# A change to a kernel

A Trainium2 kernel in raw Bass. Each change is traced through the code before it is run; then its result is given, and at the end why.

## The inputs

From the reference program:

~~~python
D_MODEL = 1024
BATCH = 1
SEQ = 1024
DEPTH = 2
CHUNK = 64
QBLOCK = 128
ROPE_THETA = 10000.0
EPS = 1e-6
MLA_HEADS = 8
MLA_Q_LORA = 384
MLA_KV_LORA = 256
MLA_NOPE = 64
MLA_ROPE = 32
MLA_V = 64
DSA_HEADS = 8
DSA_HEAD_DIM = 64
DSA_IDX_HEADS = 4
DSA_IDX_DIM = 64
DSA_TOPK_MAX = 256
SWA_HEADS = 8
SWA_KV_HEADS = 2
SWA_HEAD_DIM = 64
SWA_WINDOW = 128
SWA_WINDOW_CHUNKS = SWA_WINDOW // CHUNK
N_BRANCHES = 3
D_FF = 2048
CONV_WIDTH = 3
IN_SPLITS = (
    MLA_Q_LORA, MLA_KV_LORA, MLA_ROPE,
    DSA_HEADS * DSA_HEAD_DIM, DSA_HEAD_DIM, DSA_HEAD_DIM,
    DSA_IDX_HEADS * DSA_IDX_DIM, DSA_IDX_DIM, DSA_IDX_HEADS,
    SWA_HEADS * SWA_HEAD_DIM, SWA_KV_HEADS * SWA_HEAD_DIM, SWA_KV_HEADS * SWA_HEAD_DIM,
    N_BRANCHES * D_MODEL,
)
IN_WIDTH = sum(IN_SPLITS)
kernel_name = "hybrid_mla_dsa_swa_convffn_encoder"
_drawn_inputs = setup_inputs
def setup_inputs(seed: int = 0) -> dict:
    key = jax.random.key(seed)
    ks = jax.random.split(key, 24)
    L, D = DEPTH, D_MODEL
    def w(k, shape, fan_in):
        return jax.random.normal(k, shape, jnp.float32) * (fan_in ** -0.5)
    def gain(k, shape):
        return 1.0 + 0.05 * jax.random.normal(k, shape, jnp.float32)
    return {
        "x": jax.random.normal(ks[0], (BATCH, SEQ, D), jnp.float32),
        "attn_norm": gain(ks[1], (L, D)),
        "w_in": w(ks[2], (L, D, IN_WIDTH), D),
        "b_gate": 0.1 * jax.random.normal(ks[3], (L, N_BRANCHES * D), jnp.float32),
        "mla_q_norm": gain(ks[4], (L, MLA_Q_LORA)),
        "mla_w_uq": w(ks[5], (L, MLA_Q_LORA, MLA_HEADS * (MLA_NOPE + MLA_ROPE)), MLA_Q_LORA),
        "mla_kv_norm": gain(ks[6], (L, MLA_KV_LORA)),
        "mla_w_ukv": w(ks[7], (L, MLA_KV_LORA, MLA_HEADS * (MLA_NOPE + MLA_V)), MLA_KV_LORA),
        "swa_sinks": 0.5 * jax.random.normal(ks[8], (L, SWA_HEADS), jnp.float32),
        "w_branch_mla": w(ks[9], (L, MLA_HEADS * MLA_V, D), MLA_HEADS * MLA_V),
        "w_branch_dsa": w(ks[10], (L, DSA_HEADS * DSA_HEAD_DIM, D), DSA_HEADS * DSA_HEAD_DIM),
        "w_branch_swa": w(ks[11], (L, SWA_HEADS * SWA_HEAD_DIM, D), SWA_HEADS * SWA_HEAD_DIM),
        "w_out": w(ks[12], (L, D, D), D),
        "ffn_norm": gain(ks[13], (L, D)),
        "w_up": w(ks[14], (L, D, D_FF), D),
        "w_gate": w(ks[15], (L, D, D_FF), D),
        "conv_w": w(ks[16], (L, CONV_WIDTH, D_FF), CONV_WIDTH),
        "conv_b": 0.1 * jax.random.normal(ks[17], (L, D_FF), jnp.float32),
        "w_down": w(ks[18], (L, D_FF, D), D_FF),
        "final_norm": gain(ks[19], (D,)),
    }
def setup_inputs(seed=0):
    import zlib
    import numpy as np
    out = dict(_drawn_inputs(seed))
    spreads = {}
    factors = {'b_gate': 6.681, 'mla_q_norm': 8.0, 'mla_kv_norm': 7.002, 'swa_sinks': 8.0}
    for name, (base, spread) in spreads.items():
        noise = np.random.default_rng([zlib.crc32(name.encode()), seed]).standard_normal(out[name].shape)
        drawn = base * np.exp(spread * noise) if base else spread * noise
        out[name] = __import__('jax').numpy.asarray(drawn.astype(out[name].dtype))
    for name, factor in factors.items():
        out[name] = (out[name] * factor).astype(out[name].dtype)
    return out
~~~

## The kernel

This version passes the check below. Parts that the changes do not touch are left out, as marked.

~~~python
from contextlib import ExitStack
import concourse.bass as bass
from concourse import mybir
import numpy as np
F32 = mybir.dt.float32
F32R = mybir.dt.float32r
BF16 = mybir.dt.bfloat16
ALU = mybir.AluOpType
ACT = mybir.ActivationFunctionType
AX = mybir.AxisListType
P = 128
D = 1024
T = 1024
HALF = 512
DEPTH = 2
KD = D // P
NB = T // P
CHUNK = 64
FF = 2048
NF = FF // P
FG = 8
GROUPS = NF // FG
HEADS = 8
PAIRS = HEADS // 2
# ... lines 25 to 36 left out
MISC_ROPE, MISC_IW, MISC_V = 0, 32, 64
# ... lines 38 to 44 left out
NW = W_FFN + GROUPS * (2 * FG + KD)
# ... lines 46 to 53 left out
assert NW % 2 == 0 and ND % 2 == 0
S_AN, S_FN, S_BG, S_QN, S_KVN, S_CW, S_CB = 0, 8, 16, 40, 43, 45, 93
NS = S_CB + NF
IDX_BLOCKS = range(TOPK // P, NB)
# ... lines 58 to 66 stand in the diff
    with ExitStack() as ctx:
        def sem(name):
            return ctx.enter_context(nc.semaphore(name))
        def small(name, shape, dt=F32):
            return ctx.enter_context(nc.sbuf_tensor(name, shape, dt))
        ident = small("ident", [P, P])
        ones = small("ones", [P, P])
        masks_all = small("masks_all", [2, P + 2 * 256 + P], BF16)
        selr, masks = masks_all[:, 0:P], masks_all[:, P:]
        sm = small("sm", [P, NS])
# ... lines 77 to 83 stand in the diff
        def put(name, shape, dt, off):
            assert base + off + 4 * int(np.prod(shape[1:])) <= nc.sbuf_usable_end, name
            return nc.alloc_sbuf_tensor_at(name, shape, dt, offset=base + off)
        K = 1024
        TB = 0
        RING = TB + 16448
        RX = RING + 24 * K
        RH = RX + 32 * K
        RG = RH + 64 * K
# ... lines 93 to 107 left out
        xt = put("xt", [P, KD, T], F32, RX)
        bias = put("bias", [P, boff(NB)], F32, RX)
# ... lines 110 to 116 stand in the diff
        mlo = put("mlo", [P, KD, T], F32R, RH + 32 * K)
        chi = put("chi", [P, CQ, T], F32R, RH)
        craw = put("craw", [P, CQ, T], F32, RH + 12 * K)
        clo = put("clo", [P, CQ, T], F32R, RH + 12 * K)
        khi = put("khi", [P, CKV, T], F32R, RH + 24 * K)
        kraw = put("kraw", [P, CKV, T], F32, RH + 32 * K)
# ... lines 123 to 132 stand in the diff
        vraw = put("vraw", [P, T], F32, RH + 54 * K)
        csq = put("csq", [P, T], F32, RH + 54 * K)
        csum = put("csum", [P, T], F32, RH + 58 * K)
# ... lines 136 to 141 left out
        ohi = put("ohi", [P, PAIRS, T], F32R, RG + 32 * K)
        olo = put("olo", [P, PAIRS, T], F32R, RG + 48 * K)
# ... lines 144 to 148 left out
        dps = ctx.enter_context(nc.psum_tensor("dps", [P, 2, T], F32))
        tps = ctx.enter_context(nc.psum_tensor("tps", [P, T], F32))
        ops = ctx.enter_context(nc.psum_tensor("ops", [P, T], F32))
# ... lines 152 to 178 left out
        v_turned = sem("v_turned")
# ... lines 180 to 191 left out
        v_set = sem("v_set")
        v_done = sem("v_done")
        q_roped = sem("q_roped")
        logits = sem("logits")
        max_done = sem("max_done")
        exp_done = sem("exp_done")
# ... lines 198 to 206 stand in the diff
        merged = sem("merged")
        sum_high = sem("sum_high")
# ... lines 209 to 228 left out
        ffn_gelu = sem("ffn_gelu")
        ffn_high = sem("ffn_high")
# ... lines 231 to 247 stand in the diff
            eng.sem_inc(passed, 1)
        block = ctx.enter_context(nc.Block())
        @block.gpsimd
        def _(pool):
            total = DEPTH * NW
# ... lines 253 to 269 left out
        def _(sp):
# ... lines 271 to 278 left out
            def rotated(dst, src, s):
                for r in range(4):
                    o = r ^ 1
                    sp.dma_start(dst[32 * r:32 * r + 32], src[32 * o:32 * o + 32]).then_inc(s, 16)
            def queries(L, br, j, tile):
# ... lines 284 to 290 stand in the diff
                        if br == SWA:
                            sp.wait_ge(tile_free, L * ND + D_SWA + n + 1)
# ... lines 293 to 295 left out
            with sp.Fori(0, DEPTH) as L:
# ... lines 297 to 323 left out
                queries(L, SWA, 0, SQ_)
                with sp.Fori(1, PAIRS) as j:
# ... lines 326 to 339 stand in the diff
                queries(L, DSA, 0, DQ)
                with sp.Fori(1, PAIRS) as j:
# ... lines 342 to 348 stand in the diff
                    k = 2 * b + u
                    sp.wait_ge(out_scaled, k + 1)
# ... lines 351 to 355 left out
        def _(pe):
            pe.sem_inc(w_used, 1)
            def dense(w, u, wcol, kt, hi, lo, free, slot, ready=None, landed=True):
# ... lines 359 to 361 left out
                first = True
                for k in range(kt):
# ... lines 364 to 366 left out
                    for a, b in ((wh, hi), (wh, lo), (wl, hi)):
                        for h in range(2):
                            mm = pe.matmul(dps[:, slot, h * HALF:(h + 1) * HALF], a,
# ... lines 370 to 374 left out
                            first = False
# ... lines 376 to 378 left out
            def statistics(count, src, ps, waited):
                pe.wait_ge(waited[0], waited[1])
                for h in range(2):
                    mm = pe.matmul(ps[:, h * HALF:(h + 1) * HALF], ones[:], src[:, h * HALF:(h + 1) * HALF],
                                   start=True, stop=True)
# ... lines 384 to 457 stand in the diff
                        for e in range(2):
                            n = 2 * u + e
                            dense(L * NW + w0 + 2 * i + u, u, lambda k, e=e: slice((e * PAIRS + k) * P, (e * PAIRS + k + 1) * P),
                                  PAIRS, ohi, olo, L * ND + d0 + 4 * i + n + 1, n % 2, landed=(e == 0))
            pe.wait_ge(const_in, 48)
            pe.wait_ge(const_set, 3)
            with pe.Fori(0, DEPTH) as L:
# ... lines 465 to 478 left out
                for b in IDX_BLOCKS:
                    for h in range(4):
# ... lines 481 to 483 left out
                        nk = (b + 1) * P
                        for c in range(0, nk, HALF):
                            e = min(c + HALF, nk)
                            mm = pe.matmul(ips[s % 2][:, c:e], iq[r, h // 2, b * P:(b + 1) * P], iq[r, 2, c:e],
# ... lines 488 to 495 left out
                pe.wait_ge(v_done, 6 * L + 1)
                wait_apart(pe, k_roped, 2 * L + 1)
                halves = (slice(0, 64), slice(64, P))
# ... lines 499 to 505 stand in the diff
                wait_apart(pe, lat_low, 5 * (L + 1))
                with pe.Fori(0, PAIRS) as j:
                    w, d = wb + W_MLAP + 2 * j, db + D_MLAP + 4 * j
                    dense(w, 0, lambda k: slice(k * 256, k * 256 + P), CQ, chi, clo, d + 1, 0)
                    dense(w, 0, lambda k: slice(k * 256 + P, k * 256 + 2 * P), CQ, chi, clo, d + 2, 1, landed=False)
# ... lines 511 to 533 stand in the diff
                with pe.Fori(1, KD // 2) as i:
                    for u in range(2):
                        dense(wb + W_OUT + 2 * i + u, u, eighth, KD, mhi, mlo, db + D_OUT + 2 * i + u + 1, u)
                statistics(stat_done, xsum, tps, (summed, KD + 3 * KD * L + KD))
# ... lines 538 to 550 left out
        def _(act_):
# ... lines 552 to 554 left out
            def norm(L, q, g0):
                norm_scale(q, None)
                act_.wait_ge(small_in, 32 * (L + 1))
                for k in range(KD):
                    act_.wait_ge(scaled, KD * q + k + 1)
                    act_.activation(hhi[:, k, :], tt[:, k % 2, :], ACT.Copy, scale=sm[:, g0 + k:g0 + k + 1]).then_inc(norm_high, 1)
# ... lines 561 to 587 stand in the diff
                if k >= 2:
                    act_.wait_ge(summed, k - 1)
                squares(None, k, k % 2, k)
            with act_.Fori(0, DEPTH) as L:
# ... lines 592 to 600 left out
                for s in range(4 * NIDX):
                    nk = (IDX_BLOCKS[s // 4] + 1) * P
# ... lines 603 to 607 left out
                with act_.Fori(0, 3 * KD // 2) as i:
                    for u in range(2):
                        act_.wait_ge(tile_done, db + GATE + 2 * i + u + 1)
                        act_.wait_ge(stored[u], 16 * (NPROJ // 2) * L + 16 * (GATE // 2) + 16 * i + 16)
                        act_.activation(stage[:, u, :], dps[:, u, :], ACT.Sigmoid,
                                        bias=sm[:, bass.ds(S_BG + 2 * i + u, 1)]).then_inc(tile_free, 1)
# ... lines 614 to 628 left out
                with act_.Fori(0, PAIRS) as j:
                    d = db + D_MLAP + 4 * j
                    for h, q in enumerate((qb, qm1)):
                        act_.wait_ge(tile_done, d + h + 1)
                        act_.activation(q[0:64, :], dps[0:64, h, :], ACT.Copy, scale=MLA_SCALE).then_inc(mq_nope, 1)
                    act_.wait_ge(tile_done, d + 3)
                    act_.activation(kb[0:64, :], dps[0:64, 0, :], ACT.Copy).then_inc(mk_nope, 1)
# ... lines 636 to 642 stand in the diff
                    attention(L, DSA, j)
                for k in range(KD):
                    act_.wait_ge(merged, 2 + 2 * KD * (L + 1))
                    act_.activation(mhi[:, k, :], acc[:, k, :], ACT.Copy).then_inc(sum_high, 1)
# ... lines 647 to 656 left out
                with act_.Fori(0, GROUPS) as g:
                    dg = db + D_FFN + g * (2 * FG + KD)
                    wait_apart(act_, summed, KD + 3 * KD * L + KD + KD * g)
                    with act_.Fori(0, FG) as f:
# ... lines 661 to 664 left out
                        act_.activation(conv[:], dps[:, 0, :], ACT.Identity,
                                        bias=sm[:, bass.ds(S_CB + FG * g + f, 1)],
                                        scale=sm[:, bass.ds(S_CW + 2 * NF + FG * g + f, 1)]).then_inc(tile_free, 1)
# ... lines 668 to 675 left out
            for k in range(KD):
                act_.wait_ge(scaled, KD * 2 * DEPTH + k + 1)
                if k >= 2:
                    act_.wait_ge(out_saved[k % 2], 16 * (k // 2))
                act_.activation(stage[:, k % 2, :], tt[:, k % 2, :], ACT.Copy, scale=fn[:, k:k + 1]).then_inc(out_scaled, 1)
# ... lines 681 to 690 stand in the diff
            dve.tensor_copy(masks_all[:], mask32[:]).then_inc(const_set, 1)
            def rstd(q):
                dve.wait_ge(root_done, q + 1)
                dve.reciprocal(rt[:], rt[:]).then_inc(rstd_done, 1)
# ... lines 695 to 710 left out
            def add_square(n, slot):
                dve.wait_ge(squared, n + 1)
                if not (isinstance(n, int) and n == 0):
# ... lines 714 to 768 stand in the diff
                for t, tab in ((1, sinT), (0, cosT)):
                    dve.scalar_tensor_tensor(qs[:, t, :], qs[:, t, :], HEAD_SCALE, tab[:], ALU.mult,
                                             ALU.mult).then_inc(rope_mul, 1)
                dve.wait_ge(rope_mul, m + 2)
                dve.tensor_tensor(qb[:], qs[:, 0, :], qs[:, 1, :], ALU.add).then_inc(q_roped, 1)
            def rope_at(L, br):
                return L * 26 + 6 + (0 if br == SWA else 10) + 2
            def rope_keys(L, br, n):
                dve.wait_ge(k_in, 80 * (n + 1))
                dve.tensor_tensor(tmpo[:], tmpo[:], sinT[:], ALU.mult).then_inc(rope_mul, 1)
# ... lines 779 to 790 stand in the diff
                        n = 2 * i + u
# ... lines 792 to 805 left out
            with dve.Fori(0, DEPTH) as L:
# ... lines 807 to 810 left out
                for t in range(3):
                    dve.tensor_tensor(iqr[:, t, :], iqr[:, t, :], sinT[:], ALU.mult).then_inc(rope_mul, 1)
                    dve.tensor_tensor(iq[:, t, :], iq[:, t, :], cosT[:], ALU.mult).then_inc(rope_mul, 1)
# ... lines 814 to 820 stand in the diff
                s = 0
                for n, b in enumerate(IDX_BLOCKS):
                    nk = (b + 1) * P
# ... lines 824 to 845 left out
                first = boff(IDX_BLOCKS[0])
                dve.tensor_scalar(bias[:, first:boff(NB)], bias[:, first:boff(NB)], TAKEN, HIDDEN, ALU.not_equal,
                                  ALU.mult).then_inc(bias_done, 1)
                dve.memset(bias[:, 0:first], 0.0).then_inc(bias_done, 1)
                dve.wait_ge(bias_done, 4 * L + 2)
                for b in range(IDX_BLOCKS[0]):
                    dve.memset(bias[0:64, boff(b + 1) - CHUNK:boff(b + 1)], HIDDEN).then_inc(bias_done, 1)
# ... lines 853 to 868 stand in the diff
                merge(L, SWA, D_SWA)
                dve.wait_ge(tile_done, db + D_MLAP)
                for c, (raw, hi, lo, kt, g0, k0) in enumerate(((craw, chi, clo, CQ, S_QN, 0),
# ... lines 872 to 898 left out
                with dve.Fori(0, PAIRS) as j:
                    d = db + D_MLAP + 4 * j
                    for h, q in enumerate((qb, qm1)):
# ... lines 902 to 904 left out
                        dve.scalar_tensor_tensor(q[64:96, :], dps[64:96, h, :], MLA_SCALE, ropeM[64:96, :], ALU.mult,
                                                 ALU.mult).then_inc(mq_mul, 1)
                        dve.wait_ge(mq_mul, n + 1)
                        dve.scalar_tensor_tensor(rope_t[64:96, :], dps[96:128, h, :], MLA_SCALE, ropeM[96:128, :],
                                                 ALU.mult, ALU.mult).then_inc(tile_free, 1)
# ... lines 910 to 920 stand in the diff
                merge(L, DSA, D_DSA)
                for k in range(KD):
                    dve.wait_ge(sum_high, KD * L + k + 1)
                    dve.tensor_tensor(mlo[:, k, :], acc[:, k, :], mhi[:, k, :].bitcast(F32),
                                      ALU.subtract).then_inc(sum_low, 1)
# ... lines 926 to 968 left out
def _layout(inp):
    f = {k: np.ascontiguousarray(np.asarray(v, dtype=np.float32)) for k, v in inp.items()}
    arange = np.arange
    seg, at = {}, 0
# ... lines 973 to 978 left out
    cols = [seg["iq"], seg["ik"], seg["ik"], seg["kr"], seg["iw"], pad(28), seg["dv"], *twin(seg["sq"]), seg["sk"],
            seg["sv"], seg["cq"], seg["ckv"], seg["dk"], seg["dk"], *twin(seg["dq"]), seg["g"]]
    cols = np.concatenate(cols)
# ... lines 982 to 998 left out
        qcols = np.concatenate([np.concatenate([h * 96 + arange(96), h * 96 + swap]) for h in range(HEADS)])
# ... lines 1000 to 1005 left out
        wall.append(np.stack([padded(tq), padded(tkv)], axis=1).reshape(2 * PAIRS, P, 1024))
# ... lines 1007 to 1016 left out
    col = lambda a: a.reshape(-1, P).T
# ... lines 1018 to 1036 left out
    masks = np.zeros((2, 2 * 256 + P), np.float32)
    for first in range(2):
# ... lines 1039 to 1051 left out
def kernel(**inputs):
# ... lines 1053 to 1056 left out
    for name, a in _layout(inputs).items():
        arrays[f"in_{name}"] = a
        args.append(nc.dram_tensor(f"in_{name}", a.shape, mybir.dt.from_np(a.dtype), kind="ExternalInput").ap())
    args.append(nc.dram_tensor("out_t", (KD, P, T), F32, kind="ExternalOutput").ap())
# ... lines 1061 to 1064 left out
~~~

## The check

Each version is built for the chip and then run in the instruction-level simulator with its race detector on. The run must end, and the outputs must be finite and agree with the reference within bounds. A version can fail by a data race, a semaphore race, a deadlock, NaN or inf, wrong values, a read of memory that it has not written, or a refusal by the build. The simulator fills memory that was never written with NaN and refuses most reads of bytes that still belong to an earlier tile.

## Change 1, to the kernel above

~~~diff
--- before.py
+++ after.py
@@ -58,9 +58,14 @@
 NIDX = len(IDX_BLOCKS)
 SWA, MLA, DSA = 0, 1, 2
 GATE_OF = (2, 0, 1)
-UNITS = 2 * NB
+PIECES = 2 * NB
+TOGETHER = {SWA: ((0, 1, 2, 3), (4, 5, 6, 7)), MLA: ((7,), (6, 0), (5, 1), (4, 2), (3,))}
+TOGETHER[DSA] = TOGETHER[MLA]
+WINDOW = 256
 def boff(b):
     return P * b * (b + 1) // 2
+def width(br, blocks):
+    return sum(WINDOW if br == SWA else (b + 1) * P for b in blocks)
 def encoder_kernel(nc, x, wall, smalls, fnorm, sinks, tables, ident_h, masks_h, out):
     proj = nc.dram_tensor("proj_scratch", (NPROJ, P, T), F32).ap()
     xs = nc.dram_tensor("x_scratch", (P, KD, T), F32).ap()
@@ -77,7 +82,9 @@
         fn = small("fn", [P, KD])
         sk = small("sk", [1, 2 * HEADS])
         eps = small("eps", [P, 1])
-        nmax = small("nmax", [P, 4])
+        nmax = small("nmax", [P, 16])
+        psum_row = small("psum_row", [P, 16])
+        pinv = small("pinv", [P, 16])
         iw = small("iw", [P, NB, 4])
         m8 = small("m8", [P, NIDX, 8])
         base = (nc.sbuf_base + 63) // 64 * 64
@@ -110,7 +117,6 @@
         qb = put("qb", [P, T], F32, RX + 18 * K)
         kb = put("kb", [P, T], F32, RX + 22 * K)
         tmpo = put("tmpo", [P, T], F32, RX + 26 * K)
-        rec = put("rec", [P, HALF], F32, RX + 30 * K)
         hhi = put("hhi", [P, KD, T], F32R, RH)
         hlo = put("hlo", [P, KD, T], F32R, RH + 32 * K)
         mhi = put("mhi", [P, KD, T], F32R, RH)
@@ -123,10 +129,9 @@
         klo = put("klo", [P, CKV, T], F32R, RH + 32 * K)
         qs = put("qs", [P, 2, T], F32, RH)
         msc = put("msc", [P, 2, T], F32, RH + 24 * K)
-        v = put("v", [P, NB, 192], F32, RH + 40 * K)
+        v = put("v", [P, NB, P], F32, RH + 40 * K)
         pr = put("pr", [P, 2, T], F32, RH + 46 * K)
-        pw = put("pw", [P, 2, 256], F32, RH + 46 * K)
-        vprev = put("vprev", [P, NB, 192], F32, RH + 48 * K)
+        vprev = put("vprev", [P, NB, P], F32, RH + 24 * K)
         gs = put("gs", [P, 2, T], F32, RH + 46 * K)
         pt = put("pt", [P, 2, T], F32, RH + 54 * K)
         rope_t = put("rope_t", [P, T], F32, RH + 54 * K)
@@ -198,9 +203,9 @@
         turned = sem("turned")
         turned_a = sem("turned_a")
         turned_b = sem("turned_b")
+        row_recip = sem("row_recip")
+        prob_scaled = sem("prob_scaled")
         out_half = sem("out_half")
-        recip = sem("recip")
-        out_norm = sem("out_norm")
         out_high = sem("out_high")
         out_low = sem("out_low")
         gate_in = [sem("gate_in0"), sem("gate_in1")]
@@ -231,17 +236,32 @@
         ffn_low = sem("ffn_low")
         out_scaled = sem("out_scaled")
         out_saved = [sem("out_saved0"), sem("out_saved1")]
-        def unit_at(L, br, j=0):
-            return L * (3 * PAIRS * UNITS) + br * PAIRS * UNITS + j * UNITS
-        def pair_at(L, br, j=0):
-            return L * (3 * PAIRS) + br * PAIRS + j
+        def counted(per_pair):
+            total = PAIRS * sum(per_pair)
+            def at(L, br, j=0):
+                return L * total + PAIRS * sum(per_pair[:br]) + j * per_pair[br]
+            return at
+        unit_at = counted([2 * len(TOGETHER[br]) for br in (SWA, MLA, DSA)])
+        wide_at = counted([2 * sum(width(br, u) > HALF for u in TOGETHER[br]) for br in (SWA, MLA, DSA)])
+        max_at = counted([2 * len(TOGETHER[SWA]), PIECES, PIECES])
+        piece_at = counted([PIECES] * 3)
+        half_at = counted([2] * 3)
+        def units(br):
+            n, piece, out = 0, 0, []
+            for hd in range(2):
+                for blocks in TOGETHER[br]:
+                    col, placed = 0, []
+                    for b in blocks:
+                        placed.append((b, col))
+                        col += WINDOW if br == SWA else (b + 1) * P
+                    out.append((n, hd, placed, piece))
+                    n, piece = n + 1, piece + len(blocks)
+            return out
+        def half_order(br):
+            return (0, 1) if br == SWA else (1, 0)
         def sink_col(L, j, hd):
             h = j + 4 * hd
             return sk[0:1, bass.ds(2 * h, 2)]
-        def half_at(L, br, j=0):
-            return L * (3 * PAIRS * 4) + br * PAIRS * 4 + j * 4
-        def turned_b_at(L, br, j=0):
-            return L * (2 * PAIRS * 8) + (br - 1) * PAIRS * 8 + j * 8
         passed = sem("passed")
         def wait_apart(eng, s, value):
             eng.wait_ge(s, value)
@@ -284,7 +304,7 @@
                 sp.dma_start(qs[:, 0, :], proj[tile + j]).then_inc(q_in, 16)
                 rotated(qs[:, 1, :], proj[tile + j], q_in)
             def gates(L, br):
-                wait_apart(sp, out_half, half_at(L, br) + 4 * PAIRS)
+                wait_apart(sp, turned, unit_at(L, br, PAIRS))
                 with sp.Fori(0, KD // 2) as b:
                     for u in range(2):
                         n = 2 * b + u
@@ -326,14 +346,14 @@
                     sp.wait_ge(q_roped, 2 * PAIRS * L + j)
                     queries(L, SWA, j, SQ_)
                 gates(L, SWA)
-                sp.wait_ge(out_low, pair_at(L, SWA) + PAIRS + 1)
+                sp.wait_ge(out_low, half_at(L, SWA, PAIRS) + 2)
                 sp.dma_start(craw[:], proj[LQ:LQ + CQ].rearrange("t p n -> p t n")).then_inc(lat_in, 16)
                 sp.dma_start(kraw[:], proj[LKV:LKV + CKV].rearrange("t p n -> p t n")).then_inc(lat_in, 16)
                 sp.dma_start(kr[0:32], proj[MISC, 0:32]).then_inc(lat_in, 16)
                 sp.dma_start(kr[32:48], proj[MISC, 16:32]).then_inc(lat_in, 16)
                 sp.dma_start(kr[48:64], proj[MISC, 0:16]).then_inc(lat_in, 16)
                 gates(L, MLA)
-                sp.wait_ge(out_low, pair_at(L, MLA) + PAIRS + 1)
+                sp.wait_ge(out_low, half_at(L, MLA, PAIRS) + 2)
                 sp.dma_start(kb[:], proj[DK]).then_inc(k_in, 16)
                 rotated(tmpo, proj[DK], k_in)
                 sp.dma_start(vraw[:], proj[MISC]).then_inc(v_in, 16)
@@ -342,7 +362,7 @@
                     sp.wait_ge(q_roped, 2 * PAIRS * L + PAIRS + j)
                     queries(L, DSA, j, DQ)
                 gates(L, DSA)
-                sp.wait_ge(out_low, pair_at(L, DSA) + PAIRS + 1)
+                sp.wait_ge(out_low, half_at(L, DSA, PAIRS) + 2)
                 sp.dma_start(xt[:], xs).then_inc(x_in, 16)
             with sp.Fori(0, KD // 2) as b:
                 for u in range(2):
@@ -384,74 +404,85 @@
                 mm.then_inc(count, 1)
             def turn_values(src):
                 for t in range(NB):
-                    mm = pe.transpose(ops[:, t * P:(t + 1) * P], src[:, t * P:(t + 1) * P], ident[:])
+                    mm = pe.transpose(tps[:, t * P:(t + 1) * P], src[:, t * P:(t + 1) * P], ident[:])
                 mm.then_inc(v_turned, 1)
             def attention(L, br, j, q_of, k_of):
-                u0 = unit_at(L, br, j)
-                def qk(n):
-                    hd, b = n // NB, n % NB
+                work = units(br)
+                n0, p0 = unit_at(L, br, j), piece_at(L, br, j)
+                def qk(unit):
+                    n, hd, placed, piece = unit
                     s = dps[:, n % 2, :]
                     q, k = q_of(hd), k_of(hd)
-                    qcols = q[:, b * P:(b + 1) * P]
                     if n >= 2:
+                        before = work[n - 2]
                         if br == DSA:
-                            pe.wait_ge(max_done, u0 + n - 1)
+                            pe.wait_ge(max_done, max_at(L, br, j) + before[3] + len(before[2]))
                         else:
-                            pe.wait_ge(exp_done, u0 + n - 1)
-                    if br == SWA:
-                        first = 256 if b == 0 else 0
-                        pe.matmul(s[:, 0:256], selr, masks[:, first:first + 256], start=True, stop=False,
-                                  skip_group_check=True)
-                        col = sink_col(L, j, hd)
-                        pe.matmul(s[:, 64:66], ones[0:1, :], col, start=False, stop=False, skip_group_check=True)
-                        if b:
-                            pe.matmul(s[:, 0:64], qcols, k[:, b * P - 64:b * P], start=False, stop=False,
+                            pe.wait_ge(exp_done, p0 + before[3] + len(before[2]))
+                    for b, o in placed:
+                        qcols = q[:, b * P:(b + 1) * P]
+                        if br == SWA:
+                            first = WINDOW if b == 0 else 0
+                            pe.matmul(s[:, o:o + WINDOW], selr, masks[:, first:first + WINDOW], start=True,
+                                      stop=False, skip_group_check=True)
+                            pe.matmul(s[:, o + 64:o + 66], ones[0:1, :], sink_col(L, j, hd), start=False, stop=False,
                                       skip_group_check=True)
-                        mm = pe.matmul(s[:, 128:256], qcols, k[:, b * P:(b + 1) * P], start=False, stop=True,
-                                       skip_group_check=True)
-                    else:
-                        nk = (b + 1) * P
-                        for c in range(0, nk, HALF):
-                            e = min(c + HALF, nk)
-                            mm = pe.matmul(s[:, c:e], qcols, k[:, c:e], start=True,
-                                           stop=True)
-                        if br == MLA:
-                            mm = pe.matmul(s[:, nk - P:nk], selr, masks[:, 512:512 + P], start=False, stop=True,
-                                           skip_group_check=True)
+                            if b:
+                                pe.matmul(s[:, o:o + 64], qcols, k[:, b * P - 64:b * P], start=False, stop=False,
+                                          skip_group_check=True)
+                            mm = pe.matmul(s[:, o + P:o + WINDOW], qcols, k[:, b * P:(b + 1) * P], start=False,
+                                           stop=True, skip_group_check=True)
+                        else:
+                            end = o + (b + 1) * P
+                            c = o
+                            while c < end:
+                                e = min((c // HALF + 1) * HALF, end)
+                                mm = pe.matmul(s[:, c:e], qcols, k[:, c - o:e - o], start=True, stop=True)
+                                c = e
+                            if br == MLA:
+                                mm = pe.matmul(s[:, end - P:end], selr, masks[:, 512:512 + P], start=False,
+                                               stop=True, skip_group_check=True)
                     mm.then_inc(logits, 1)
-                def turn(n):
-                    b = n % NB
-                    pe.wait_ge(exp_done, u0 + n + 1)
-                    tiles = 2 if br == SWA else b + 1
-                    src = pw[:, n % 2, :] if br == SWA else pr[:, n % 2, :]
-                    for t in range(tiles):
-                        mm = pe.transpose(tps[:, t * P:(t + 1) * P], src[:, t * P:(t + 1) * P], ident[:])
+                def turn(unit):
+                    n, hd, placed, piece = unit
+                    pe.wait_ge(prob_scaled, p0 + piece + len(placed))
+                    for t in range(width(br, [b for b, _ in placed]) // P):
+                        mm = pe.transpose(tps[:, t * P:(t + 1) * P], pr[:, n % 2, t * P:(t + 1) * P], ident[:])
                     mm.then_inc(turned, 1)
-                def pv(n):
-                    hd, b = n // NB, n % NB
-                    pe.wait_ge(turned_a, u0 + n + 1)
-                    if br != SWA and b >= 4:
-                        pe.wait_ge(turned_b, turned_b_at(L, br, j) + hd * 4 + b - 4 + 1)
-                    if b % 4 == 0:
-                        pe.wait_ge(out_norm, half_at(L, br, j) + 2 * hd + b // 4 + 1)
-                    w = slice(0, P) if hd == 0 else slice(64, 192)
-                    o = ops[:, b * P:(b + 1) * P]
-                    if br == SWA:
-                        pe.matmul(o, vprev[:, b, w], pt[:, n % 2, 0:P], start=True, stop=False)
-                        mm = pe.matmul(o, v[:, b, w], pt[:, n % 2, P:2 * P], start=False, stop=True)
-                    else:
-                        for t in range(b + 1):
-                            mm = pe.matmul(o, v[:, t, w], pt[:, n % 2, t * P:(t + 1) * P],
-                                           start=(t == 0), stop=(t == b))
-                    if b % 4 == 3:
-                        mm.then_inc(out_half, 1)
-                qk(0)
-                qk(1)
-                for n in range(UNITS):
-                    turn(n)
-                    if n + 2 < UNITS:
-                        qk(n + 2)
-                    pv(n)
+                def pv(unit):
+                    n, hd, placed, piece = unit
+                    pe.wait_ge(turned_a, n0 + n + 1)
+                    wide = sum(width(br, [b for b, _ in w[2]]) > HALF for w in work[:n + 1])
+                    if width(br, [b for b, _ in placed]) > HALF:
+                        pe.wait_ge(turned_b, wide_at(L, br, j) + wide)
+                    for b, o in placed:
+                        half = b // 4
+                        if first_use[half] == (n, b):
+                            pe.wait_ge(out_low, half_at(L, br, j) + 1 + half_order(br).index(half))
+                        vcol = slice(0, 64) if br == DSA else slice(64 * hd, 64 * hd + 64)
+                        out_ = ops[64 * hd:64 * hd + 64, b * P:(b + 1) * P]
+                        if br == SWA:
+                            pe.matmul(out_, vprev[:, b, vcol], pt[:, n % 2, o:o + P], start=True, stop=False)
+                            mm = pe.matmul(out_, v[:, b, vcol], pt[:, n % 2, o + P:o + 2 * P], start=False, stop=True)
+                        else:
+                            for t in range(b + 1):
+                                mm = pe.matmul(out_, v[:, t, vcol], pt[:, n % 2, o + t * P:o + (t + 1) * P],
+                                               start=(t == 0), stop=(t == b))
+                        if last_use[half] == (n, b):
+                            mm.then_inc(out_half, 1)
+                first_use, last_use = {}, {}
+                for n, hd, placed, piece in work:
+                    for b, o in placed:
+                        first_use.setdefault(b // 4, (n, b))
+                        last_use[b // 4] = (n, b)
+                assert all(first_use[h][0] < len(work) // 2 for h in first_use)
+                qk(work[0])
+                qk(work[1])
+                for n, unit in enumerate(work):
+                    turn(unit)
+                    if n + 2 < len(work):
+                        qk(work[n + 2])
+                    pv(unit)
             def merge(L, br, w0, d0):
                 with pe.Fori(0, KD // 4) as i:
                     for u in range(2):
@@ -499,7 +530,7 @@
                 with pe.Fori(0, PAIRS) as j:
                     pe.wait_ge(q_roped, 2 * PAIRS * L + j + 1)
                     attention(L, SWA, j, lambda h: qb[halves[h], :], lambda h: kb[halves[h], :])
-                wait_apart(pe, out_low, pair_at(L, SWA) + PAIRS + 1)
+                wait_apart(pe, out_low, half_at(L, SWA, PAIRS) + 2)
                 merge(L, SWA, W_SWA, D_SWA)
                 for i, (src, kt) in enumerate(((csum, CQ), (csum, CKV))):
                     statistics(lat_stat, src, tps, (lat_sum, 5 * L + (CQ if i == 0 else CQ + CKV)))
@@ -511,23 +542,21 @@
                     dense(w + 1, 1, lambda k: slice(k * 256, k * 256 + P), CKV, khi, klo, d + 3, 0)
                     dense(w + 1, 1, lambda k: slice(k * 256 + P, k * 256 + 2 * P), CKV, khi, klo, d + 4, 1, landed=False)
                     pe.wait_ge(tile_free, d + 4 + 2)
-                    pe.wait_ge(out_norm, half_at(L, MLA, j) + 2)
                     turn_values(tmpo)
                     pe.wait_ge(v_done, 6 * L + 2 + j)
                     pe.wait_ge(mq_rope, 8 * L + 2 * j + 2)
                     attention(L, MLA, j, lambda h: (qb, qm1)[h][0:96, :], lambda h: (kb, km1)[h][0:96, :])
-                wait_apart(pe, out_low, pair_at(L, MLA) + PAIRS + 1)
+                wait_apart(pe, out_low, half_at(L, MLA, PAIRS) + 2)
                 merge(L, MLA, W_MLA, D_MLA)
                 pe.wait_ge(tile_free, db + D_DSA + 2)
                 pe.wait_ge(v_in, 32 * L + 32)
-                pe.wait_ge(out_norm, half_at(L, DSA) + 2)
                 turn_values(vraw)
                 pe.wait_ge(v_done, 6 * L + 6)
                 wait_apart(pe, k_roped, 2 * L + 2)
                 with pe.Fori(0, PAIRS) as j:
                     pe.wait_ge(q_roped, 2 * PAIRS * L + PAIRS + j + 1)
                     attention(L, DSA, j, lambda h: qb[halves[h], :], lambda h: kb[halves[h], :])
-                wait_apart(pe, out_low, pair_at(L, DSA) + PAIRS + 1)
+                wait_apart(pe, out_low, half_at(L, DSA, PAIRS) + 2)
                 merge(L, DSA, W_DSA, D_DSA)
                 dense(wb + W_OUT, 0, eighth, KD, mhi, mlo, db + D_OUT + 1, 0, ready=(sum_low, KD * L))
                 dense(wb + W_OUT + 1, 1, eighth, KD, mhi, mlo, db + D_OUT + 2, 1)
@@ -561,27 +590,33 @@
             def squares(first, k, slot, n):
                 act_.activation(sqx[:, slot, :], xt[:, k, :], ACT.Square).then_inc(squared, 1)
             def attention(L, br, j):
-                u0 = unit_at(L, br, j)
-                def expo(n):
-                    b = n % NB
-                    act_.wait_ge(max_done, u0 + n + 1)
-                    nk = 256 if br == SWA else (b + 1) * P
-                    if br == DSA:
-                        act_.activation(pr[:, n % 2, 0:nk], msc[:, n % 2, 0:nk], ACT.Exp, bias=nmax[:, n % 4:n % 4 + 1],
-                                        scale=-1.0).then_inc(exp_done, 1)
-                    else:
-                        dst = pw if br == SWA else pr
-                        act_.activation(dst[:, n % 2, 0:nk], dps[:, n % 2, 0:nk], ACT.Exp,
-                                        bias=nmax[:, n % 4:n % 4 + 1]).then_inc(exp_done, 1)
-                expo(0)
-                for n in range(UNITS):
-                    if n + 1 < UNITS:
-                        expo(n + 1)
-                    act_.wait_ge(turned, u0 + n + 1)
-                    nk = 256 if br == SWA else min((n % NB + 1) * P, HALF)
-                    act_.activation(pt[:, n % 2, 0:nk], tps[:, 0:nk], ACT.Copy).then_inc(turned_a, 1)
-                act_.wait_ge(out_norm, half_at(L, br, j) + 4 + 2)
-                act_.activation(ohi[:, bass.ds(j, 1), :].rearrange("p a n -> p (a n)"), tmpo[:], ACT.Copy).then_inc(out_high, 1)
+                work = units(br)
+                n0, p0, m0 = unit_at(L, br, j), piece_at(L, br, j), max_at(L, br, j)
+                def expo(unit):
+                    n, hd, placed, piece = unit
+                    for i, (b, o) in enumerate(placed):
+                        nk = WINDOW if br == SWA else (b + 1) * P
+                        c = 4 * (n % 4) + i
+                        if br == DSA:
+                            act_.wait_ge(max_done, m0 + piece + i + 1)
+                        elif i == 0:
+                            act_.wait_ge(max_done, m0 + (n + 1 if br == SWA else piece + len(placed)))
+                        src, scale = (msc, -1.0) if br == DSA else (dps, 1.0)
+                        act_.activation(pr[:, n % 2, o:o + nk], src[:, n % 2, o:o + nk], ACT.Exp,
+                                        bias=nmax[:, c:c + 1], scale=scale,
+                                        accum_out=psum_row[:, c:c + 1]).then_inc(exp_done, 1)
+                expo(work[0])
+                for n, unit in enumerate(work):
+                    if n + 1 < len(work):
+                        expo(work[n + 1])
+                    act_.wait_ge(turned, n0 + n + 1)
+                    w = min(width(br, [b for b, _ in unit[2]]), HALF)
+                    act_.activation(pt[:, n % 2, 0:w], tps[:, 0:w], ACT.Copy).then_inc(turned_a, 1)
+                for i, half in enumerate(half_order(br)):
+                    act_.wait_ge(out_half, half_at(L, br, j) + i + 1)
+                    c = slice(half * HALF, (half + 1) * HALF)
+                    act_.activation(ohi[:, bass.ds(j, 1), c].rearrange("p a n -> p (a n)"), ops[:, c],
+                                    ACT.Copy).then_inc(out_high, 1)
             act_.wait_ge(const_set, 3)
             act_.wait_ge(x_in, 16)
             for k in range(KD):
@@ -636,7 +671,6 @@
                     act_.wait_ge(mq_rope, 8 * L + 2 * j + 2)
                     act_.activation(km1[0:64, :], dps[64:128, 0, :], ACT.Copy).then_inc(tile_free, 1)
                     act_.wait_ge(tile_done, d + 4)
-                    act_.wait_ge(out_low, pair_at(L, MLA, j) + 1)
                     act_.activation(tmpo[:], dps[:, 1, :], ACT.Copy).then_inc(tile_free, 1)
                     attention(L, MLA, j)
                 with act_.Fori(0, PAIRS) as j:
@@ -681,10 +715,9 @@
         @block.vector
         def _(dve):
             dve.sem_inc(tile_free, 2)
-            dve.sem_inc(out_norm, 2)
             dve.sem_inc(ffn_low, 1)
             dve.sem_inc(merged, 2)
-            dve.sem_inc(out_low, 1)
+            dve.sem_inc(out_low, 2)
             dve.memset(ones[:], 1.0).then_inc(const_set, 1)
             dve.memset(eps[:], EPS).then_inc(const_set, 1)
             dve.wait_ge(const_in, 48)
@@ -714,55 +747,60 @@
                     dve.wait_ge(summed, n)
                 dve.tensor_tensor(xsum[:], xsum[:], sqx[:, slot, :], ALU.add).then_inc(summed, 1)
             def attention(L, br, j):
-                u0, h0, t0 = unit_at(L, br, j), half_at(L, br, j), None
-                def top(n):
-                    b = n % NB
-                    (wait_apart(dve, logits, u0 + n + 1) if br == DSA else dve.wait_ge(logits, u0 + n + 1))
-                    nk = 256 if br == SWA else (b + 1) * P
+                work = units(br)
+                n0, p0, m0 = unit_at(L, br, j), piece_at(L, br, j), max_at(L, br, j)
+                def top(unit):
+                    n, hd, placed, piece = unit
+                    c = 4 * (n % 4)
+                    if br == SWA:
+                        dve.wait_ge(logits, n0 + n + 1)
+                        dve.tensor_reduce(nmax[:, c:c + 4], dps[:, n % 2, :].rearrange("p (b k) -> p b k", k=WINDOW),
+                                          AX.X, ALU.max, negate=True).then_inc(max_done, 1)
+                        return
                     if br == DSA:
+                        wait_apart(dve, logits, n0 + n + 1)
                         if n >= 2:
-                            wait_apart(dve, exp_done, u0 + n - 1)
-                        dve.tensor_tensor_reduce(out=msc[:, n % 2, 0:nk], in0=dps[:, n % 2, 0:nk],
-                                                 in1=bias[:, boff(b):boff(b) + nk], scale=-1.0, scalar=3e38,
-                                                 op0=ALU.add, op1=ALU.min,
-                                                 accum_out=nmax[:, n % 4:n % 4 + 1]).then_inc(max_done, 1)
+                            wait_apart(dve, exp_done, p0 + work[n - 2][3] + len(work[n - 2][2]))
                     else:
-                        dve.tensor_reduce(nmax[:, n % 4:n % 4 + 1], dps[:, n % 2, 0:nk], AX.X, ALU.max,
-                                          negate=True).then_inc(max_done, 1)
-                def evacuate(n):
-                    b = n % NB
-                    if br == SWA or b < 4:
-                        return
-                    dve.wait_ge(turned, u0 + n + 1)
-                    dve.tensor_copy(pt[:, n % 2, HALF:(b + 1) * P], tps[:, HALF:(b + 1) * P]).then_inc(turned_b, 1)
-                def normalise(n):
-                    hd, b = n // NB, n % NB
-                    if b % 4 != 3:
-                        return
-                    if n == 3:
-                        dve.wait_ge(out_low, pair_at(L, br, j) + 1)
-                    i = 2 * hd + b // 4
-                    c = slice(HALF * (b // 4), HALF * (b // 4) + HALF)
-                    o, s = (slice(0, 64), slice(64, P)) if hd == 0 else (slice(64, P), slice(0, 64))
-                    dve.wait_ge(out_half, h0 + i + 1)
-                    dve.wait_ge(out_norm, h0 + i + 2)
-                    dve.reciprocal(rec[o, :], ops[s, c]).then_inc(recip, 1)
-                    dve.wait_ge(recip, h0 + i + 1)
-                    dve.tensor_tensor(tmpo[o, c], ops[o, c], rec[o, :], ALU.mult).then_inc(out_norm, 1)
-                top(0)
-                top(1)
-                for n in range(UNITS):
-                    evacuate(n)
-                    if n + 2 < UNITS:
-                        top(n + 2)
-                    if n >= 1:
-                        normalise(n - 1)
-                normalise(UNITS - 1)
-                pj = pair_at(L, br, j)
-                dve.wait_ge(out_high, pj + 1)
-                dve.tensor_tensor(olo[:, bass.ds(j, 1), :].rearrange("p a n -> p (a n)"), tmpo[:],
-                                  ohi[:, bass.ds(j, 1), :].rearrange("p a n -> p (a n)").bitcast(F32),
-                                  ALU.subtract).then_inc(out_low, 1)
+                        dve.wait_ge(logits, n0 + n + 1)
+                    for i, (b, o) in enumerate(placed):
+                        nk = (b + 1) * P
+                        if br == DSA:
+                            dve.tensor_tensor_reduce(out=msc[:, n % 2, o:o + nk], in0=dps[:, n % 2, o:o + nk],
+                                                     in1=bias[:, boff(b):boff(b) + nk], scale=-1.0, scalar=3e38,
+                                                     op0=ALU.add, op1=ALU.min,
+                                                     accum_out=nmax[:, c + i:c + i + 1]).then_inc(max_done, 1)
+                        else:
+                            dve.tensor_reduce(nmax[:, c + i:c + i + 1], dps[:, n % 2, o:o + nk], AX.X, ALU.max,
+                                              negate=True).then_inc(max_done, 1)
+                def divide(unit):
+                    n, hd, placed, piece = unit
+                    c = 4 * (n % 4)
+                    dve.wait_ge(exp_done, p0 + piece + len(placed))
+                    dve.reciprocal(pinv[:, c:c + len(placed)], psum_row[:, c:c + len(placed)]).then_inc(row_recip, 1)
+                    dve.wait_ge(row_recip, n0 + n + 1)
+                    for i, (b, o) in enumerate(placed):
+                        nk = WINDOW if br == SWA else (b + 1) * P
+                        dve.tensor_scalar(pr[:, n % 2, o:o + nk], pr[:, n % 2, o:o + nk], pinv[:, c + i:c + i + 1],
+                                          None, ALU.mult).then_inc(prob_scaled, 1)
+                def evacuate(unit):
+                    n, hd, placed, piece = unit
+                    w = width(br, [b for b, _ in placed])
+                    if w > HALF:
+                        dve.wait_ge(turned, n0 + n + 1)
+                        dve.tensor_copy(pt[:, n % 2, HALF:w], tps[:, HALF:w]).then_inc(turned_b, 1)
+                top(work[0])
+                for n, unit in enumerate(work):
+                    if n + 1 < len(work):
+                        top(work[n + 1])
+                    divide(unit)
+                    evacuate(unit)
+                for i, half in enumerate(half_order(br)):
+                    dve.wait_ge(out_high, half_at(L, br, j) + i + 1)
+                    c = slice(half * HALF, (half + 1) * HALF)
+                    hi = ohi[:, bass.ds(j, 1), c].rearrange("p a n -> p (a n)").bitcast(F32)
+                    dve.tensor_tensor(olo[:, bass.ds(j, 1), c].rearrange("p a n -> p (a n)"), ops[:, c], hi,
+                                      ALU.subtract).then_inc(out_low, 1)
             def rope_queries(L, br, j, n):
                 dve.wait_ge(q_in, 80 * (n + 1))
                 m = rope_at(L, br) + 2 * j
@@ -779,12 +817,10 @@
                 dve.tensor_tensor(kb[:], kb[:], cosT[:], ALU.mult).then_inc(rope_mul, 1)
                 dve.wait_ge(rope_mul, rope_at(L, br))
                 dve.tensor_tensor(kb[:], kb[:], tmpo[:], ALU.add).then_inc(k_roped, 1)
-            def place_values(ps, a, b, last, n):
-                dve.wait_ge(v_turned, last)
-                ps8 = ps[:].rearrange("p (t c) -> p t c", c=P)
-                dve.tensor_copy(v[:, :, 0:64], ps8[:, :, a:a + 64]).then_inc(v_set, 1)
-                dve.wait_ge(v_set, n)
-                dve.tensor_copy(v[:, :, 128:192], ps8[:, :, b:b + 64]).then_inc(v_done, 1)
+            def place_values(col, cols, turned_):
+                dve.wait_ge(v_turned, turned_)
+                ps8 = tps[:].rearrange("p (t c) -> p t c", c=P)
+                dve.tensor_copy(v[:, :, 0:cols], ps8[:, :, col:col + cols]).then_inc(v_done, 1)
             def merge(L, br, d0):
                 with dve.Fori(0, KD // 2) as i:
                     for u in range(2):
@@ -814,7 +850,7 @@
                     dve.wait_ge(rope_mul, L * 26 + 2 * t + 2)
                     dve.tensor_tensor(iq[:, t, :], iq[:, t, :], iqr[:, t, :], ALU.add).then_inc(idx_rope, 1)
                 dve.wait_ge(v_turned, 7 * L + 1)
-                dve.tensor_scalar(iw[:], ops[:].rearrange("p (t c) -> p t c", c=P)[:, :, MISC_IW:MISC_IW + 4],
+                dve.tensor_scalar(iw[:], tps[:].rearrange("p (t c) -> p t c", c=P)[:, :, MISC_IW:MISC_IW + 4],
                                   IDX_SCALE, None, ALU.mult).then_inc(iw_done, 1)
                 dve.wait_ge(iw_done, L + 1)
                 dve.wait_ge(x_saved, 16 * (L + 1))
@@ -853,16 +889,13 @@
                 dve.wait_ge(bias_done, 4 * L + 4)
                 rope_keys(L, SWA, 2 * L)
                 dve.wait_ge(tile_done, db + NPROJ)
-                dve.memset(v[:, :, 64:128], 1.0).then_inc(v_set, 1)
                 dve.memset(vprev[:], 0.0).then_inc(v_set, 1)
-                dve.wait_ge(v_set, 11 * L + 2)
-                dve.memset(vprev[:, :, 64:128], 1.0).then_inc(v_set, 1)
+                dve.wait_ge(v_set, 2 * L + 1)
                 dve.wait_ge(v_turned, 7 * L + 2)
-                ps8 = ops[:].rearrange("p (t c) -> p t c", c=P)
-                for c0, c1 in ((0, 0), (128, 64)):
-                    dve.tensor_copy(vprev[0:64, 1:NB, c0:c0 + 64], ps8[64:128, 0:NB - 1, c1:c1 + 64]).then_inc(v_set, 1)
-                dve.wait_ge(v_set, 11 * L + 5)
-                place_values(ops, 0, 64, 7 * L + 2, 11 * L + 6)
+                ps8 = tps[:].rearrange("p (t c) -> p t c", c=P)
+                dve.tensor_copy(vprev[0:64, 1:NB, :], ps8[64:128, 0:NB - 1, :]).then_inc(v_set, 1)
+                dve.wait_ge(v_set, 2 * L + 2)
+                place_values(0, P, 7 * L + 2)
                 with dve.Fori(0, PAIRS) as j:
                     rope_queries(L, SWA, j, 2 * PAIRS * L + j)
                     attention(L, SWA, j)
@@ -910,11 +943,11 @@
                         dve.wait_ge(tile_free, 2 + d + h + 1)
                         dve.tensor_tensor(q[64:96, :], q[64:96, :], rope_t[64:96, :], ALU.add).then_inc(mq_rope, 1)
                         dve.wait_ge(mq_rope, n + 1)
-                    place_values(ops, 0, 64, 7 * L + 3 + j, 11 * L + 7 + j)
+                    place_values(0, P, 7 * L + 3 + j)
                     attention(L, MLA, j)
                 merge(L, MLA, D_MLA)
                 rope_keys(L, DSA, 2 * L + 1)
-                place_values(ops, MISC_V, MISC_V, 7 * L + 7, 11 * L + 11)
+                place_values(MISC_V, 64, 7 * L + 7)
                 with dve.Fori(0, PAIRS) as j:
                     rope_queries(L, DSA, j, 2 * PAIRS * L + PAIRS + j)
                     attention(L, DSA, j)
~~~

### Trace

1. Hunks, in order.
   - Constants: `UNITS` becomes `PIECES` = 16; `TOGETHER`, `WINDOW` and `width` are new.
   - Small tensors: `nmax` grows to 16 columns; `psum_row` and `pinv` are new.
   - Placed buffers: `rec` and `pw` go. `v` shrinks to [P, 8, 128]. `vprev` shrinks and moves to RH+24K.
   - Semaphores: `row_recip` and `prob_scaled` come in; `recip` and `out_norm` go.
   - Counters: `counted` builds `unit_at`, `wide_at`, `max_at`, `piece_at` and `half_at`.
   - SP: `gates` waits on `turned`; the branch-end waits on `out_low` are recounted.
   - PE: `turn_values` targets `tps`; `qk`, `turn` and `pv` work on grouped blocks; `pv` writes `ops[64*hd:64*hd+64]`.
   - ACT: `expo` gains `accum_out`; it copies `ops` to `ohi` per half; one wait before the `tmpo` write goes.
   - DVE: `top`, `divide`, `evacuate` and the `olo` halves; `place_values`; `iw` and `vprev` read `tps`; `v_set` is recounted.

2. Groups. SWA has 2 units per head, each 4*256 = 1024 columns. MLA and DSA have (7), (6,0), (5,1), (4,2) = 1024 each and (3) = 512. Units per pair are 4, 10, 10; wide units 4, 8, 8; pieces 16 each. `max_at` uses 4, 16, 16, matching one SWA reduce per unit and one per piece elsewhere. `half_at` uses 2, matching two `out_half`, `out_high` and `out_low` increments per pair.

3. Do grouped logits damage each other? MLA unit (6,0): block 6 writes 0:512 and 512:896, then its mask adds at 768:896 with `start=False`. Block 0 then writes 896:1024 with `start=True`. The Trainium skill's PSUM page says such a start clears the bank's bits, not data, and block 6 is already complete. Block 0's mask then finds its own bits set. Unit (4,2) splits as 0:512, 512:640, 640:1024, so no matmul crosses a bank. SWA puts two windows in each bank, one completed before the next. This closes.

4. First trips of MLA. PE issues `qk` 0 and 1. DVE tops 0 and 1. ACT waits `m0 + piece + len(placed)` before its first exp, so ACT and DVE do not read one `dps` bank together. `divide(0)` waits `exp_done` >= p0+1, takes the reciprocal, waits `row_recip` >= n0+1 and scales `pr`. PE turns at `prob_scaled` >= p0+1; `qk(2)` needs `exp_done` >= p0+1, already met. `pv(0)` needs `turned_a` >= n0+1 and `turned_b` >= wide+1; DVE reaches `evacuate(0)` right after `divide(0)`. There is no cycle. In DSA, `qk(2)` needs only `max_done`, and `top(2)` needs unit 0's exp, both available.

5. Middle and last trips. Unit 4, block 3, has width 512: no `evacuate`, and `pv` skips the `turned_b` wait. Unit 5 asks for 5 wide units: 4 from head 0 plus its own. Unit 9 makes no request. The last `prob_scaled` wait is p0+15+1.

6. Can slots be overwritten early? `expo(n+1)` follows ACT's wait for `turned` of n-1, so `pr[(n+1)%2]` is free. `pt[n%2]` is written after `turned(n)`, which follows `pv(n-2)` on PE, whose matmuls complete in program order. Could reciprocal n overwrite `pinv` while scale n-4 reads it? That scale's `prob_scaled` leads to `turned`, then ACT's later exp, then the `exp_done` awaited by `divide(n)`. The same chain covers `psum_row`; `nmax` is covered by the `exp_done` that `divide(n-4)` awaited before `top(n)`. `divide` also waits between reciprocal and scale, which the Vector page requires for a scalar operand.

7. Output halves. MLA: first uses are half 1 at (0,7) and half 0 at (1,0); last uses are (8,4) and (9,3), in `half_order` (1,0). SWA: first uses (0,0), (1,4); last (2,3), (3,7). With preset 2, pair p waits 2p+1 and 2p+2, reached only when the previous pair's same half is subtracted. The order flip between branches is covered by `wait_apart(pe, out_low, half_at(...PAIRS) + 2)`. ACT reads one bank of `ops` while DVE may read the other. DVE's subtraction has one PSUM and one SBUF input, which is legal.

8. Is `ops[64:128]` a legal output? It is a 64-column stationary operand with output start partition 64; the TensorE page allows column tiles at 0/32/64/96. Starts for head 1 clear only quadrants 2 and 3, so head 0's rows survive.

9. Values. `v[:, :, 0:128]` holds both heads, picked by `64 * hd`; DSA copies 64 columns from MISC_V and both heads use 0:64. The former all-ones columns summed every probability including the sink; `accum_out` sums the same row. The sink row meets zero rows of `vprev`. `v_set` now counts 2 per layer, against waits 2L+1 and 2L+2. `v_done` is still 1+4+1 = 6.

10. `vprev` at RH+24K..28K. It lies in `hhi`, which PE reads during projection; the memset follows `tile_done >= db + NPROJ`. `qs` ends at 8K, `pr` starts at 46K. `khi` comes after the SWA branch, `msc` serves DSA. `gs` at 46K..54K overlaps only `pr`, whose last reads end with `turned`, so the new gate wait suffices.

11. `tps` as the destination for values. In MLA, PE already waited for `turned_a` and `turned_b` of the previous pair, and `v_done` precedes the next `turn`. For SWA, `v_done >= 6L+1` follows both the `vprev` and `v` copies. The `iw` read is harder: `ips` and the PE waits around the index matmuls are left out. If `ips[0]` is `tps`, an `iw_done` wait must precede s = 0; no printed line decides that. After the index loop, SWA's write to `ops` is behind ACT's exps, themselves behind its index reads.

12. `tmpo` without the removed wait: the next ACT write follows `tile_done >= d+4`, issued by PE after the previous `turn_values`. For j = 0 the read of `tmpo` in `rope_keys` is ordered through `k_roped`, then PE. `ohi` and `olo` are rewritten only after new `out_half`, behind PE's merge.

13. Space. `nmax` grows 48 bytes and the two new tensors take 128: 176 in all. The small tensors printed sum to 3432 before; the placed area through `olo` is 16448 + 188416 = 204864. That makes 208472 after, below about 212992 (208 KiB), with the starting base not printed.

14. No fault follows from the printed lines. The riskiest new access is the use of `tps` for turned values; within attention `pe.wait_ge(v_done, ...)` closes it, while the index phase rests on unprinted waits. The forecast is a pass, with a race on `tps` in the index phase as the main remaining risk.

Verdict before the run: it passes the check (chance of passing: 80 in 100).

### Result

The version passed the check.

## Why change 1 passed

A near version failed with a data race:

~~~text
PsumBankConflict: PSUM bank conflict (core 0): Activation READ(dps) and the earlier DVE READ(dps) both use PSUM bank 3, partitions 0-31, and nothing orders them: the earlier instruction is DVE instruction #636 and engine Activation is only synchronized with DVE instructions through #635.
Prior Instruction I-4725 : DVE TensorReduce out=[dt.float32@nmax_set+5:[[16, 128], [1, 1]]] in=[dt.float32@dps_set+1920:[[2048, 128], [1, 128]]] op=AluOpType.max axis=AxisListType.X negate=True  update:S[max_done]++1
[cut]
~~~

From that version to this one:

~~~diff
--- before.py
+++ after.py
@@ -598,6 +598,8 @@
                         nk = WINDOW if br == SWA else (b + 1) * P
                         c = 4 * (n % 4) + i
-                        if i == 0 or br != SWA:
-                            act_.wait_ge(max_done, m0 + (n if br == SWA else piece + i) + 1)
+                        if br == DSA:
+                            act_.wait_ge(max_done, m0 + piece + i + 1)
+                        elif i == 0:
+                            act_.wait_ge(max_done, m0 + (n + 1 if br == SWA else piece + len(placed)))
                         src, scale = (msc, -1.0) if br == DSA else (dps, 1.0)
                         act_.activation(pr[:, n % 2, o:o + nk], src[:, n % 2, o:o + nk], ACT.Exp,
~~~

The easiest place to break is a `dps` bank shared by two grouped blocks. MLA packs `(6, 0)` into one slot. Block 6 takes columns 0:896 and block 0 takes 896:1024, so both have columns in the slot's upper bank. DVE reduces them one at a time, and ACT's exps read the same PSUM.

The near version waited for `m0 + (n if br == SWA else piece + i) + 1`, which covers only the block about to be exponentiated. Its message names a DVE reduce into `nmax` column 5 from `dps` offset 1920 = 1024 + 896, width 128. That is slot 1, block 0. The ACT read is likely block 6's exp over 0:896, released by block 6's own reduce while block 0's was still unordered.

The rule is stated by the message, and the PSUM page agrees: two engines must not access one bank and quadrant at once, even when both only read and the columns are disjoint.

The passing line waits before a unit's first exp for `m0 + (n + 1 if br == SWA else piece + len(placed))`, so all of the unit's reduces are done. SWA has one reduce per unit. DSA may wait per piece because its exp reads `msc`, which is in SBUF.

The trace in hindsight. Step 4 decided it: ACT "waits `m0 + piece + len(placed)` before its first exp, so ACT and DVE do not read one `dps` bank together". That is exactly the line the near version lacked. Step 14, however, ranked `tps` as the riskiest access and did not return to this one.

Step 10 is false in "`gs` at 46K..54K overlaps only `pr`". `hlo` and `mlo`, each 32K long from RH+32K, also cover those bytes.

Step 11 left the index phase's use of `tps` open, resting on omitted lines, and step 13 lacked the starting base. The pass settles both for the build and the simulator: the space sufficed and no race was reported. It settles nothing about the chip, which was not run.

To carry over. When several blocks are packed into one PSUM slot and two engines each read them block by block, check for every shared bank that the second engine waits for all of the first engine's reads there, not only for the block it is about to use.
